# A change to a kernel

A Trainium2 kernel in raw Bass. Each change is traced through the code before it is run; then its result is given, and at the end why.

## The inputs

From the reference program:

~~~python
D_MODEL = 2048
BATCH = 1
SEQ = 256
DEPTH = 1
CHUNK = 64
EPS = 1e-5
SSD_EXPAND = 2
SSD_D_INNER = SSD_EXPAND * D_MODEL
SSD_HEAD_DIM = 64
SSD_HEADS = SSD_D_INNER // SSD_HEAD_DIM
SSD_GROUPS = 8
SSD_HEADS_PER_GROUP = SSD_HEADS // SSD_GROUPS
SSD_STATE = 128
SSD_CONV = 4
SSD_CONV_DIM = SSD_D_INNER + 2 * SSD_GROUPS * SSD_STATE
MLA_HEADS = 16
MLA_Q_RANK = 512
MLA_KV_RANK = 512
MLA_NOPE = 128
MLA_ROPE = 64
MLA_V = 128
MLA_QK = MLA_NOPE + MLA_ROPE
ROPE_THETA = 10000.0
Q_BLOCK = 128
N_BRANCH = 2
PEER_HEADS = 8
PEER_N_KEYS = 128
PEER_EXPERTS = PEER_N_KEYS * PEER_N_KEYS
PEER_TOPK = 16
PEER_D_KEY = 256
PEER_HALF = PEER_D_KEY // 2
PEER_TOKEN_BLOCK = 128
DEEPNORM_ALPHA = (2 * DEPTH) ** 0.25
DEEPNORM_BETA = (8 * DEPTH) ** -0.25
IN_WIDTHS = (SSD_D_INNER, SSD_CONV_DIM, SSD_HEADS, MLA_Q_RANK, MLA_KV_RANK, MLA_ROPE, N_BRANCH * D_MODEL)
IN_DIM = sum(IN_WIDTHS)
IN_OFFSETS = tuple(int(v) for v in np.cumsum(IN_WIDTHS)[:-1])
~~~

The reference program's inputs, by name, type and shape:

~~~text
x: float32 [1, 256, 2048]
c: float32 [1, 2048]
positions: int32 [1, 256]
w_ada: float32 [1, 2048, 12288]
b_ada: float32 [1, 12288]
w_in: float32 [1, 2048, 15488]
b_gate: float32 [1, 4096]
conv_w: float32 [1, 4, 6144]
conv_b: float32 [1, 6144]
dt_bias: float32 [1, 64]
A_log: float32 [1, 64]
D_skip: float32 [1, 64]
ssd_norm_w: float32 [1, 4096]
w_ssd_out: float32 [1, 4096, 2048]
q_norm_w: float32 [1, 512]
w_uq: float32 [1, 512, 3072]
kv_norm_w: float32 [1, 512]
w_ukv: float32 [1, 512, 4096]
w_mla_out: float32 [1, 2048, 2048]
w_mix_out: float32 [1, 2048, 2048]
ln1_g: float32 [1, 2048]
ln1_b: float32 [1, 2048]
peer_w_q: float32 [1, 2048, 2048]
peer_keys_1: float32 [1, 128, 128]
peer_keys_2: float32 [1, 128, 128]
peer_u: float32 [1, 16384, 2048]
peer_v: float32 [1, 16384, 2048]
ln2_g: float32 [1, 2048]
ln2_b: float32 [1, 2048]
~~~

## The kernel

This version passes the check below. Parts that the changes do not touch are left out, as marked.

~~~python
import math
from contextlib import ExitStack
import numpy as np
import concourse.bass as bass
from concourse import mybir
F32 = mybir.dt.float32
F32R = mybir.dt.float32r
U32 = mybir.dt.uint32
I32 = mybir.dt.int32
ALU = mybir.AluOpType
ACT = mybir.ActivationFunctionType
AX_X = mybir.AxisListType.X
ds = bass.ds
P = 128
D = 2048
SEQ = 256
BLK = SEQ // P
DC = D // P
EPS = 1e-5
SSD_IN = 2 * D
HEADS = 64
HD = 64
GROUPS = 8
HG = HEADS // GROUPS
CONV_DIM = SSD_IN + 2 * GROUPS * P
CT = CONV_DIM // P
MLA_HEADS = 16
RANK = 512
RC = RANK // P
NOPE, ROPE, MV = 128, 64, 128
PEER_HEADS, KEYS, TOPK = 8, 128, 16
ALPHA = 2 ** 0.25
SCALE = (NOPE + ROPE) ** -0.5
W = 512
SBUF_START = 16384 - 32
QH, KVH = NOPE + ROPE, NOPE + MV
COL_Z = 0
COL_X = SSD_IN
COL_B = COL_X + SSD_IN
COL_C = COL_B + GROUPS * P
COL_DT = SSD_IN + CONV_DIM
COL_QA = COL_DT + HEADS
# ... lines 43 to 48 stand in the diff
COLS_T1, COLS_T2 = 120, 248
PC_CW = (0, 48, COLS_T1, COLS_T1 + 48)
PC_C, PC_QN, PC_KVN = 96, 112, 116
PC_NW, PC_CB, PC_BG, PC_ADA = COLS_T1 + 96, COLS_T2, COLS_T2 + 48, COLS_T2 + 80
COLS_ALL = 360
U_LOW = 0
U_ATT, N_ATT = 10, 8
U_MLA, N_MLA = 42, 8
U_SSD, N_SSD = 58, 20
U_G0, N_G0 = 138, 8
U_SO, N_SO = 154, 16
U_MIX, N_MIX = 186, 8
# ... lines 61 to 66 stand in the diff
    c[:, C_ID:C_ID + P] = np.eye(P)
    c[:, C_UP:C_UP + P] = r[:, None] <= r[None, :]
    c[:, C_ST:C_ST + P] = r[:, None] > r[None, :]
    c[:, C_ONE:C_ONE + P] = 1.0
    c[0, C_MK + 192:C_MK + 256] = -1e30
    c[0, C_MQ:C_MQ + 64] = 1.0
    c[:, C_IOTA:C_IOTA + TOPK] = np.arange(TOPK)
    c[:, C_FREQ:C_FREQ + 32] = (10000.0 ** (-np.arange(0, ROPE, 2) / ROPE)).astype(np.float32)
    c[:, C_EPS] = EPS
    return c
class Steps:
    def __init__(self, eng, sem):
        self.eng, self.sem, self.n, self.trips = eng, sem, 0, 0
    def step(self, ins):
        self.n += 1
        ins.then_inc(self.sem, 1)
    def wait(self, but=0):
        self.eng.wait_ge(self.sem, self.trips + self.n - but)
    def link(self, ins):
        self.step(ins)
        self.wait()
    def enter(self, i, per, first=0):
        self.trips, self.per, self.at = i * per - first * per, per, self.n
# ... lines 90 to 92 left out
def build(nc, a, out, stop="all"):
    ctx = ExitStack()
    with ctx:
        KB = 1024
        def at(name, offset, shape, dt=F32):
            return nc.alloc_sbuf_tensor_at(name, shape, dt, offset=SBUF_START + int(offset))
        small = [160]
        def sm(name, shape, dt=F32):
# ... lines 101 to 104 left out
        def sem(name):
            return ctx.enter_context(nc.semaphore(name))
        con = sm("con", [P, C_ALL])
        cols = sm("cols", [P, COLS_ALL])
        csil = sm("csil", [P, DC])
        adacol = sm("adacol", [P, 2 * DC])
        dtb = sm("dtb", [P, HEADS])
        anegA = sm("anegA", [P, HEADS])
        dskip = sm("dskip", [P, HEADS])
# ... lines 114 to 117 left out
        cos2 = sm("cos2", [P, BLK, ROPE])
        sin2 = sm("sin2", [P, BLK, ROPE])
        keysT = sm("keysT", [P, 2, KEYS])
        st = sm("st", [P, 64])
        acc = sm("acc", [P, 2, W])
# ... lines 123 to 129 left out
        h_hi = at("h_hi", 78 * KB, [P, DC, SEQ], F32R)
        h_lo = at("h_lo", 94 * KB, [P, DC, SEQ], F32R)
# ... lines 132 to 136 left out
        xnT = at("xnT", 142 * KB, [P, DC, SEQ])
        oT = at("oT", 126 * KB, [P, DC, SEQ])
        cqT_hi = at("cqT_hi", 142 * KB, [P, RC, SEQ], F32R)
        cqT_lo = at("cqT_lo", 146 * KB, [P, RC, SEQ], F32R)
        ckT_hi = at("ckT_hi", 150 * KB, [P, RC, SEQ], F32R)
        ckT_lo = at("ckT_lo", 154 * KB, [P, RC, SEQ], F32R)
        yT = at("yT", 126 * KB, [P, 2 * DC, SEQ])
        yT_lo = at("yT_lo", 126 * KB, [P, 2 * DC, SEQ], F32R)
        mx_hi = at("mx_hi", 126 * KB, [P, DC, SEQ], F32R)
        mx_lo = at("mx_lo", 142 * KB, [P, DC, SEQ], F32R)
# ... lines 147 to 152 stand in the diff
        krows = at("krows", 160 * KB, [P, 2, KEYS])
        posi = at("posi", 161 * KB, [P, BLK], I32)
        posf = at("posf", 161 * KB + 32, [P, BLK])
        ang = at("ang", 161 * KB + 64, [P, BLK, 32])
        turn = at("turn", 161 * KB + 512, [P, BLK, 32])
        angs = at("angs", 162 * KB, [P, 2, BLK, 32])
        cn = at("cn", 158 * KB, [P, BLK, RANK])
        junk = at("junk", 162 * KB, [P, RANK])
        sp = [at(f"sp{j}", 166 * KB + 512 * j, [P, BLK, HEADS]) for j in range(6)]
        krt = at("krt", 170 * KB, [P, BLK, ROPE])
        krs = at("krs", 170 * KB + 512, [P, BLK, ROPE])
# ... lines 164 to 223 left out
        ps = ctx.enter_context(nc.psum_tensor("ps", [P, 2, 2, W], F32))
        aux = ctx.enter_context(nc.psum_tensor("aux", [P, 4, W], F32))
        auxf = aux[:, :, :].rearrange("p b n -> p (b n)")
        psf = ps[:, :, :, :].rearrange("p a b n -> p (a b n)")
        raw_full = [sem(f"raw_full{j}") for j in range(4)]
        hi_ready = sem("hi_ready")
        lo_ready = sem("lo_ready")
        pe_used = sem("pe_used")
        params_in = sem("params_in")
# ... lines 233 to 238 stand in the diff
        ada2_used = sem("ada2_used")
        ada3_full = [sem(f"ada3_full{j}") for j in range(2)]
# ... lines 241 to 248 left out
        c_ready = sem("c_ready")
        x_normed = sem("x_normed")
        x_turned = sem("x_turned")
        xT_ready = sem("xT_ready")
        angles_ready = sem("angles_ready")
        sines_ready = sem("sines_ready")
        h_full = sem("h_full")
        h_hi_ready = sem("h_hi_ready")
        h_ready = sem("h_ready")
# ... lines 258 to 261 left out
        cn_split = sem("cn_split")
# ... lines 263 to 341 left out
        held = sem("held")
        dve_step = sem("dve_step")
# ... lines 344 to 355 stand in the diff
        def on(phase):
            return order.index(phase) <= upto
        last_unit = {"setup": U_LOW, "low": U_ATT, "att": U_MLA, "mla": U_SSD, "ssd": U_G0, "g0": U_SO,
                     "so": U_MIX, "mix": U_WQ, "h2": U_WQ, "wq": U_END, "all": U_END}[stop]
# ... lines 360 to 363 left out
        def _(sp_):
            def load(base, j, i, per, src):
                n = base + j
                sp_.wait_ge(lo_ready, i * per + (n + 1))
                sp_.sem_inc(held, 1)
                kcs, width = src.shape[1:]
                dst = raw[:, n % 4, :, 0:width] if kcs == 4 else \
                    raw[:, n % 4].rearrange("p a b -> p (a b)")[:, 0:kcs * width].rearrange(
                        "p (kc n) -> p kc n", kc=kcs)
# ... lines 373 to 461 stand in the diff
                    sp_.dma_start(out[0, b * P:(b + 1) * P, :], fin[:, :]).then_inc(out_done, 16)
                sp_.wait_ge(out_done, 16 * BLK)
        @block.tensor
        def _(pe):
            mm = nc.tensor.matmul
            def wait_unit(base, j, i, per):
                pe.wait_ge(lo_ready, i * per + (base + j + 5))
            def token_unit(base, j, i, per, x_hi, x_lo, k0, klast, outs, width=W, kcs=4, used=True):
                wait_unit(base, j, i, per)
                n = (base + j) % 2
                hi, lo = whi[:, n], wlo[:, n]
                if kcs != 4:
                    hi, lo = (w.rearrange("p a b -> p (a b)")[:, 0:kcs * width].rearrange(
                        "p (kc n) -> p kc n", kc=kcs) for w in (hi, lo))
                for kc in range(kcs):
                    k = k0 + kc
                    for b in range(BLK):
                        t = slice(b * P, b * P + P)
                        mm(outs[b], x_hi[:, k, t], hi[:, kc, 0:width], start=(k == 0), stop=False)
                        mm(outs[b], x_lo[:, k, t], hi[:, kc, 0:width], start=False, stop=False)
                        last = mm(outs[b], x_hi[:, k, t], lo[:, kc, 0:width], start=False, stop=(k == klast))
                if used:
                    last.then_inc(pe_used, 1)
            def channel_unit(base, j, i, per, x_hi, x_lo, k0, klast, tiles, kcs=4, used=True, width=P):
                wait_unit(base, j, i, per)
                n = (base + j) % 2
                hi, lo = whi[:, n], wlo[:, n]
                if kcs != 4:
                    hi, lo = (w.rearrange("p a b -> p (a b)")[:, 0:kcs * width].rearrange(
# ... lines 491 to 502 left out
            pe.sem_inc(pe_used, 2)
            pe.sem_inc(diff_done, 2)
            pe.sem_inc(acc_summed, 2)
            pe.wait_ge(params_in, 16 * 18)
            for j, (first, n) in enumerate(((0, COLS_T1), (COLS_T1, P), (COLS_T2, COLS_ALL - COLS_T2))):
                last = nc.tensor.transpose(aux[:, 0, first:first + n], rows[0:n, j, :], ident[0:n, 0:n])
            last.then_inc(rows_turned, 1)
# ... lines 510 to 515 stand in the diff
                if r >= 2:
                    pe.wait_ge(xT_ready, r - 1)
# ... lines 518 to 534 stand in the diff
                    pe.wait_ge(cn_ready, s + 1)
                    for t in range(RC):
                        for b in range(BLK):
                            last = nc.tensor.transpose(
# ... lines 539 to 557 stand in the diff
                        last = nc.tensor.transpose(aux[:, b, 64 * k:64 * k + 64], dk[:, k, b * P:b * P + P],
                                                   ident[0:64, 0:64])
# ... lines 560 to 565 left out
            if on("att"):
                pe.wait_ge(cn_split, 2)
# ... lines 568 to 762 left out
        def _(act):
            F = nc.scalar.activation
            S = Steps(act, act_step)
            def hi(base, j, i, per, cols_=W):
                n = base + j
                act.wait_ge(raw_full[n % 4], full_count(base, j, i, per))
                act.wait_ge(pe_used, i * per + (n + 1))
                F(whi[:, n % 2, :, 0:cols_], raw[:, n % 4, :, 0:cols_], ACT.Copy).then_inc(hi_ready, 1)
            def hi_flat(base, j, i, per, count):
                n = base + j
                act.wait_ge(raw_full[n % 4], full_count(base, j, i, per))
                act.wait_ge(pe_used, i * per + (n + 1))
                F(whi[:, n % 2].rearrange("p a b -> p (a b)")[:, 0:count],
                  raw[:, n % 4].rearrange("p a b -> p (a b)")[:, 0:count], ACT.Copy).then_inc(hi_ready, 1)
            def slab_done(base, j, i, per):
                act.wait_ge(pe_used, i * per + (base + j + 3))
            def root(dst, src, scale):
                F(dst, src, ACT.Sqrt, bias=con[:, C_EPS:C_EPS + 1], scale=scale).then_inc(std_ready, 1)
# ... lines 781 to 786 stand in the diff
            F(anegA[:, :], anegA[:, :], ACT.Exp).then_inc(neg_a, 1)
            for b in range(BLK):
                norm_root(b + 1)
# ... lines 790 to 806 stand in the diff
                        if s or b:
                            act.wait_ge(sumsq_ready, 2 * s + b)
                        F(junk[:, :], ps[:, s, b, :], ACT.Square, accum_out=st[:, 32 + 2 * s + b:33 + 2 * s + b])\
# ... lines 810 to 812 left out
                def split_cn(s, norm_col, dst):
                    act.wait_ge(cn_turned, s + 1)
# ... lines 815 to 831 stand in the diff
                    hi(U_ATT, k, 0, 0)
                    if k == 0:
                        split_cn(1, PC_KVN, ckT_hi)
# ... lines 835 to 837 left out
                F(kpeT[:, :], aux[:, 3, 0:SEQ], ACT.Copy).then_inc(kpe_read, 1)
            act.sem_inc(row_stored, 16)
            def ada2_bias(slab):
                act.wait_ge(row_stored, slab * 16 + 16)
                nc.scalar.dma_start(adarow[:, :], a["b_ada"][:, ds(slab * W + ADA1 * W, W)]).then_inc(bias_in, 16)
            def ada2_store(slab):
                act.wait_ge(row_ready, slab + 2)
                nc.scalar.dma_start(ada_rows[:, ds(slab * W, W)], adarow[:, :]).then_inc(row_stored, 16)
            if on("att"):
                with act.Fori(0, 4) as i:
# ... lines 848 to 852 left out
                    F(qr[:, :, :, :].rearrange("p b h n -> p (b h n)"), ps[:, 0, 0, :], ACT.Copy).then_inc(qr_copied, 1)
# ... lines 854 to 1035 left out
        def _(dve):
# ... lines 1037 to 1039 left out
            def lo(base, j, i, per, cols_=W):
                n = base + j
                dve.wait_ge(hi_ready, i * per + (n + 1))
                V.tensor_tensor(wlo[:, n % 2, :, 0:cols_], raw[:, n % 4, :, 0:cols_],
                                whi[:, n % 2, :, 0:cols_].bitcast(F32), ALU.subtract).then_inc(lo_ready, 1)
            def lo_flat(base, j, i, per, count):
# ... lines 1046 to 1048 left out
                V.tensor_tensor(flat(wlo[:, n % 2]), flat(raw[:, n % 4]), flat(whi[:, n % 2]).bitcast(F32),
                                ALU.subtract).then_inc(lo_ready, 1)
            def slab_done(base, j, i, per):
                dve.wait_ge(pe_used, i * per + (base + j + 3))
# ... lines 1053 to 1061 left out
            def normalise(dst, src, number):
                stats(src)
                moments()
# ... lines 1065 to 1071 stand in the diff
            dve.sem_inc(row_used, ROWS)
            dve.wait_ge(rows_turned, 1)
# ... lines 1074 to 1080 stand in the diff
                    if k == 0:
                        last = V.tensor_scalar(acc_, tile[:, kc, :], csil[:, k:k + 1], None, ALU.mult)
                    else:
                        last = V.scalar_tensor_tensor(acc_, tile[:, kc, :], csil[:, k:k + 1], acc_, ALU.mult, ALU.add)
# ... lines 1085 to 1104 stand in the diff
            S.wait()
            c1 = 6.28125
            c2 = float(np.float32(np.round((2 * math.pi - c1) * 2 ** 21) / 2 ** 21))
            c3 = float(np.float32(2 * math.pi - c1 - c2))
            for k in range(2):
                link(V.tensor_scalar(turn[:, :, :], ang[:, :, :], 1 / (2 * math.pi), 0.25 * k, ALU.mult, ALU.add))
                link(V.tensor_scalar(turn[:, :, :], turn[:, :, :], 12582912.0, None, ALU.add))
                link(V.tensor_scalar(turn[:, :, :], turn[:, :, :], 12582912.0, None, ALU.subtract))
                src = ang
                for c in (c1, c2, c3):
                    link(V.scalar_tensor_tensor(angs[:, k], turn[:, :, :], -c, src[:, :, :] if src is ang else src,
                                                ALU.mult, ALU.add))
                    src = angs[:, k]
# ... lines 1118 to 1147 stand in the diff
                        dve.wait_ge(ada3_full[e], (slab - ADA_SSD) * 64 + 16 * (q + 1))
                    else:
                        dve.wait_ge(ada2_full[j % 4], slab * 32 + 16 * (j // 4 + 1))
# ... lines 1151 to 1161 stand in the diff
                    rsqrt(st[:, 36 + 2 * s:38 + 2 * s], s + 3)
                    if s:
                        dve.wait_ge(cn_turned, s)
                    for b in range(BLK):
                        last = V.tensor_scalar(cn[:, b, :], ps[:, s, b, :], st[:, 36 + 2 * s + b:37 + 2 * s + b],
                                               None, ALU.mult)
                        S.step(last) if b == 0 else last.then_inc(cn_ready, 1)
                def split_cn(s, norm_col, dst_hi, dst_lo):
                    for t in range(RC):
                        dve.wait_ge(cn_hi_ready, RC * s + (t | 1) + 1)
                        last = V.scalar_tensor_tensor(
                            dst_lo[:, t, :], auxf[:, 1024 * s + t * SEQ:1024 * s + (t + 1) * SEQ],
# ... lines 1174 to 1190 stand in the diff
                dve.wait_ge(dk_turned, 2)
                bc = dtb[:, :].unsqueeze(1).broadcast_to([P, BLK, HEADS])
                link(V.tensor_tensor(sp[0][:, :, :], aux[:, 0:2, 0:HEADS], bc, ALU.add))
                link(V.tensor_scalar(sp[1][:, :, :], sp[0][:, :, :], -1.0, None, ALU.mult))
                V.tensor_tensor(sp[2][:, :, :], sp[0][:, :, :], sp[1][:, :, :], ALU.min).then_inc(sp_x, 1)
                dve.wait_ge(sines_ready, 4)
                S.step(V.tensor_tensor(krt[:, :, :], aux[:, 0:2, 64:128], cos2[:, :, :], ALU.mult))
                V.tensor_tensor(krs[:, :, :], aux[:, 0:2, 64:128], sin2[:, :, :], ALU.mult).then_inc(b_free, 1)
                dve.wait_ge(b_free, 1)
                S.wait()
                for e in range(2):
                    S.step(V.tensor_tensor(kpe2[:, :, e, 0:32], krt[:, :, 0:32], krs[:, :, 32:64], ALU.subtract))
                    last = V.tensor_tensor(kpe2[:, :, e, 32:64], krs[:, :, 0:32], krt[:, :, 32:64], ALU.add)
                    S.step(last) if e == 0 else last.then_inc(kpe_ready, 1)
# ... lines 1205 to 1268 left out
            if on("mla"):
# ... lines 1270 to 1274 left out
                with dve.Fori(0, 2) as i:
                    S.enter(i, 4 + 2 * (DC - 1))
                    for s in range(2):
                        slab = i * 2 + (ADA_MLA + s)
# ... lines 1279 to 1288 left out
            if on("ssd"):
                SSD_STEPS = 25 + DC - 1
                def ssd_pair(i, first):
                    for g in range(2):
                        u = 10 * g
                        grp = i * 2 + g
                        slab = grp + ADA_SSD
# ... lines 1296 to 1495 left out
            if on("all"):
                dve.wait_ge(ln2_in, 32)
                dve.wait_ge(qT_a, 4)
                for b in range(BLK):
# ... lines 1500 to 1539 left out
                    V.tensor_tensor(fin[:, :], fin[:, :], ln2[:, 1, :], ALU.add).then_inc(fin_ready, 1)
        @block.gpsimd
        def _(pool):
            G = nc.gpsimd
            S = Steps(pool, pool_step)
            def ada2(slab, q, in_ssd=False):
                for e in range(2):
                    j = 2 * q + e
                    if in_ssd:
                        pool.wait_ge(ada3_used, (slab - ADA_SSD) * 8 + (j + 1))
# ... lines 1550 to 1556 stand in the diff
                with pool.Fori(0, 8 if on("mla") else 4) as i:
                    for q in range(4):
                        ada2(i, q)
            if on("ssd"):
                pool.wait_ge(ada2_used, 4 + 8 * ADA_SSD)
                pool.wait_ge(decay_ready, 1)
                pool.wait_ge(params_in, 16 * 18)
                pool.wait_ge(pe_used, U_SSD + 2)
# ... lines 1565 to 1594 left out
            if on("mix"):
# ... lines 1596 to 1603 left out
                for k, n in enumerate(("ln1_g", "ln1_b")):
                    G.dma_start(ln1[:, k, :], a[n].broadcast_to([P, D])).then_inc(res_in, 16)
            if on("h2"):
                pool.wait_ge(ada_in_ready, 16 * 4)
                G.tensor_scalar(scale2, scale2, 1.0, None, ALU.add).then_inc(scale_plus, 1)
            if on("all"):
                pool.wait_ge(h2_ready, BLK)
                for k, n in enumerate(("ln2_g", "ln2_b")):
                    G.dma_start(ln2[:, k, :], a[n].broadcast_to([P, D])).then_inc(ln2_in, 16)
                for b in range(BLK):
                    base = b * PEER_HEADS * 2 * TOPK
                    def pair(i):
                        for k in range(2):
                            pool.wait_ge(expert_ready, i * 2 + (PEER_HEADS * b + k + 1))
                            for s, table in enumerate(("peer_u", "peer_v")):
                                for e in range(TOPK):
                                    r = base + (2 * k + s) * TOPK + e
                                    if b == 0 and r in (0, 1):
                                        pool.wait_ge(lo_ready, U_END + 3 + r)
# ... lines 1623 to 1625 left out
                                    pool.sem_inc(held, 1)
                                    G.indirect_dma_start(
                                        out=rrow[:, r % ROWS, :], out_offset=None, in_=a[table][0],
                                        in_offset=bass.IndirectOffsetOnAxis(ap=eid[:, k, e:e + 1], axis=0))\
                                        .then_inc(row_full[r % ROWS], 16)
# ... lines 1631 to 1646 stand in the diff
    build(nc, aps, out)
    result = run_bass_kernel_spmd(nc, [arrays], core_ids=[0])
    return result.results[0]["out"]
~~~

## The check

Each version is built for the chip and then run in the instruction-level simulator with its race detector on. The run must end, and the outputs must be finite and agree with the reference within bounds. A version can fail by a data race, a semaphore race, a deadlock, NaN or inf, wrong values, a read of memory that it has not written, or a refusal by the build. The simulator fills memory that was never written with NaN and refuses most reads of bytes that still belong to an earlier tile. The race detector takes semaphore waits and drains, with what follows from them, as order. Queue order serves between TensorE's matmuls and transposes, except in the row-tile case below; on another engine it does not order a compute instruction's write after an earlier compute instruction's read, whatever the distance. It also counts as data races, when nothing orders them, two engines on one PSUM bank and 32-partition quadrant, reads included; two matmuls from different row tiles of one tiling mode into one bank and quadrant; and two Pool instructions in which different Q7 cores both read or both write the same 16 partitions, the cores being counted from each operand's start partition. A wait on an engine's compute instruction covers its earlier compute instructions. Most reads of SBUF or PSUM bytes last written under another tensor's name are refused, padding included.

## Change 1, to the kernel above

~~~diff
--- before.py
+++ after.py
@@ -43,6 +43,8 @@
 COL_KVA = COL_QA + RANK
 COL_KR = COL_KVA + RANK
 COL_G = COL_KR + ROPE
+COL_END = COL_G + 2 * D
+S_Z, S_X, S_LOW, S_G = 0, 8, 16, 18
 C_ID, C_UP, C_ST, C_ONE, C_MK, C_MQ, C_IOTA, C_FREQ = 0, 128, 256, 384, 512, 768, 896, 912
 C_EPS = 944
 C_ALL = 945
@@ -61,6 +63,7 @@
 U_WQ, N_WQ = 202, 8
 U_END = 218
 ADA1, ADA_MLA, ADA_SSD, ADA_ALL = 8, 4, 8, 16
+QUARTERS, ADA_V = 4, 7
 def constants():
     c = np.zeros((P, C_ALL), np.float32)
     r = np.arange(P)
@@ -147,6 +150,7 @@
         h2_hi = at("h2_hi", 126 * KB, [P, DC, SEQ], F32R)
         h2_lo = at("h2_lo", 142 * KB, [P, DC, SEQ], F32R)
         ada_in = at("ada_in", 174 * KB, [P, 4, 4, W])
+        ada1_acc = at("ada1_acc", 110 * KB, [P, 2, 2 * W])
         ada2_in = at("ada2_in", 190 * KB, [P, 4, 2, W])
         adarow = at("adarow", 206 * KB, [1, W])
         rows = at("rows", 158 * KB, [P, 3, P])
@@ -233,6 +237,7 @@
         x_loaded = sem("x_loaded")
         ada_full = [sem(f"ada_full{j}") for j in range(4)]
         ada_used = sem("ada_used")
+        ada_pe_used = sem("ada_pe_used")
         acc_ready = sem("acc_ready")
         acc_summed = sem("acc_summed")
         ada2_full = [sem(f"ada2_full{j}") for j in range(4)]
@@ -344,12 +349,8 @@
         act_step = sem("act_step")
         pool_step = sem("pool_step")
         probe_done = sem("probe_done")
-        def kview(w):
-            return w[0].rearrange("(kc p) n -> p kc n", p=P)
-        w_ada, w_in = kview(a["w_ada"]), kview(a["w_in"])
-        w_uq, w_ukv = kview(a["w_uq"]), kview(a["w_ukv"])
-        w_so, w_mo = kview(a["w_ssd_out"]), kview(a["w_mla_out"])
-        w_mix, w_pq = kview(a["w_mix_out"]), kview(a["peer_w_q"])
+        def unit(name, u, kcs=4):
+            return a[name][ds(u * P, P), :].rearrange("p (kc n) -> p kc n", kc=kcs)
         ada_rows = nc.dram_tensor("ada_rows", (1, ADA_ALL * W), F32, kind="Internal").ap()
         order = ["setup", "low", "att", "mla", "ssd", "g0", "so", "mix", "h2", "wq", "all"]
         upto = order.index(stop)
@@ -373,89 +374,69 @@
                 sp_.dma_start(dst, src).then_inc(raw_full[n % 4], 16)
             def small_in(dst, src):
                 sp_.dma_start(dst, src).then_inc(params_in, 16)
-            def rowsof(ap, first, n):
-                return ap.rearrange("a (r p) -> (a r) p", p=P)[first:first + n, :]
-            small_in(rows[PC_C:PC_C + DC, 0, :], rowsof(a["c"], 0, DC))
-            for j in range(4):
-                small_in(rows[48 * (j % 2):48 * (j % 2) + 48, j // 2, :], rowsof(a["conv_w"][0], j * CT, CT))
-            small_in(rows[PC_QN:PC_QN + RC, 0, :], rowsof(a["q_norm_w"], 0, RC))
-            small_in(rows[PC_KVN:PC_KVN + RC, 0, :], rowsof(a["kv_norm_w"], 0, RC))
-            small_in(rows[96:96 + 2 * DC, 1, :], rowsof(a["ssd_norm_w"], 0, 2 * DC))
-            small_in(rows[0:CT, 2, :], rowsof(a["conv_b"], 0, CT))
-            small_in(rows[CT:CT + 2 * DC, 2, :], rowsof(a["b_gate"], 0, 2 * DC))
-            small_in(rows[CT + 2 * DC:CT + 4 * DC, 2, :], rowsof(a["b_ada"], 0, 2 * DC))
             small_in(con[:, :], a["consts"])
-            small_in(krows[:, 0, :], a["peer_keys_1"][0])
-            small_in(krows[:, 1, :], a["peer_keys_2"][0])
-            with nc.allow_non_contiguous_dma(reason="256 positions, one for each token"):
-                small_in(posi[:, :], a["positions"].rearrange("b (t p) -> p (b t)", p=P))
-            small_in(dtb[:, :], a["dt_bias"].broadcast_to([P, HEADS]))
-            small_in(anegA[:, :], a["A_log"].broadcast_to([P, HEADS]))
-            small_in(dskip[:, :], a["D_skip"].broadcast_to([P, HEADS]))
-            def ada1_unit(i, u):
-                sp_.wait_ge(ada_used, i * 8 + (u + 1))
-                sp_.sem_inc(held, 1)
-                sp_.dma_start(ada_in[:, u % 4], w_ada[:, 4 * (u % 4):4 * (u % 4) + 4, ds(i * 2 * W + (u // 4) * W, W)])\
-                    .then_inc(ada_full[u % 4], 16)
-            for u in range(4):
-                ada1_unit(0, u)
             for b in range(BLK):
                 sp_.dma_start(x_in[:, b, :], a["x"][0, b * P:(b + 1) * P, :]).then_inc(x_loaded, 16)
-            for u in range(4, 8):
-                ada1_unit(0, u)
-            with sp_.Fori(1, 4) as i:
-                for u in range(8):
-                    ada1_unit(i, u)
+            def ada1_chunk(q, j):
+                n = 8 * q + j
+                if n >= 4:
+                    q0, j0 = divmod(n - 4, 8)
+                    if j0 < ADA_V:
+                        sp_.wait_ge(ada_used, q0 * ADA_V + j0 + 1)
+                    else:
+                        sp_.wait_ge(ada_pe_used, q0 * (8 - ADA_V) + j0 - ADA_V + 1)
+                sp_.dma_start(ada_in[:, n % 4], unit("p_ada1", n)).then_inc(ada_full[n % 4], 16)
+            for q in range(QUARTERS):
+                for j in range(8):
+                    ada1_chunk(q, j)
+                    if q and j == 0:
+                        for s in range(2):
+                            load(U_LOW, 2 * (q - 1) + s, 0, 0, unit("p_in", S_LOW * 4 + 4 * s + q - 1))
             if on("low"):
-                for s, col in enumerate((COL_QA, COL_KVA)):
-                    for q in range(4):
-                        load(U_LOW, 4 * s + q, 0, 0, w_in[:, 4 * q:4 * q + 4, col:col + W])
-                for k, col in enumerate((COL_DT, COL_KR)):
-                    load(U_LOW, 8 + k, 0, 0, w_in[:, :, col:col + 64])
+                for s in range(2):
+                    load(U_LOW, 6 + s, 0, 0, unit("p_in", S_LOW * 4 + 4 * s + 3))
+                for k in range(2):
+                    load(U_LOW, 8 + k, 0, 0, unit("p_dk", k, DC))
             if on("att"):
                 with sp_.Fori(0, 4) as i:
                     for k in range(2):
-                        load(U_ATT, k, i, N_ATT, w_uq[:, :, ds(i * 4 * QH + k * 2 * QH, 2 * QH)])
+                        load(U_ATT, k, i, N_ATT, unit("p_uq", i * 2 + k))
                     for k in range(2):
-                        load(U_ATT, 2 + k, i, N_ATT, w_ukv[:, :, ds(i * 4 * KVH + k * 2 * KVH, 2 * KVH)])
+                        load(U_ATT, 2 + k, i, N_ATT, unit("p_ukv", i * 2 + k))
                     for q in range(4):
-                        load(U_ATT, 4 + q, i, N_ATT, w_in[:, 4 * q:4 * q + 4, ds(i * W + (COL_G + D), W)])
+                        load(U_ATT, 4 + q, i, N_ATT, unit("p_in", i * 4 + ((S_G + 4) * 4 + q)))
             if on("mla"):
                 with sp_.Fori(0, 2) as i:
                     for u in range(8):
-                        load(U_MLA, u, i, N_MLA, w_mo[:, 4 * (u % 4):4 * (u % 4) + 4, ds(i * 2 * W + (u // 4) * W, W)])
+                        load(U_MLA, u, i, N_MLA, unit("p_mo", i * 8 + u))
             if on("ssd"):
                 with sp_.Fori(0, 4) as i:
                     for g in range(2):
                         for q in range(4):
-                            load(U_SSD, 10 * g + q, i, N_SSD,
-                                 w_in[:, 4 * q:4 * q + 4, ds(i * 2 * W + (COL_X + g * W), W)])
-                        for k, col in enumerate((COL_B, COL_C)):
-                            load(U_SSD, 10 * g + 4 + k, i, N_SSD, w_in[:, :, ds(i * 2 * P + (col + g * P), P)])
+                            load(U_SSD, 10 * g + q, i, N_SSD, unit("p_in", i * 8 + ((S_X + g) * 4 + q)))
+                        for k in range(2):
+                            load(U_SSD, 10 * g + 4 + k, i, N_SSD, unit("p_bc", i * 2 + (GROUPS * k + g), DC))
                         for q in range(4):
-                            load(U_SSD, 10 * g + 6 + q, i, N_SSD,
-                                 w_in[:, 4 * q:4 * q + 4, ds(i * 2 * W + (COL_Z + g * W), W)])
+                            load(U_SSD, 10 * g + 6 + q, i, N_SSD, unit("p_in", i * 8 + ((S_Z + g) * 4 + q)))
             if on("g0"):
                 with sp_.Fori(0, 2) as i:
                     for u in range(8):
-                        load(U_G0, u, i, N_G0,
-                             w_in[:, 4 * (u % 4):4 * (u % 4) + 4, ds(i * 2 * W + COL_G + (u // 4) * W, W)])
+                        load(U_G0, u, i, N_G0, unit("p_in", i * 8 + (S_G * 4 + u)))
             if on("so"):
                 with sp_.Fori(0, 2) as i:
                     for u in range(16):
-                        load(U_SO, u, i, N_SO,
-                             w_so[:, 4 * (u % 8):4 * (u % 8) + 4, ds(i * 2 * W + (u // 8) * W, W)])
+                        load(U_SO, u, i, N_SO, unit("p_so", i * 16 + u))
             if on("mix"):
                 with sp_.Fori(0, 2) as i:
                     for u in range(8):
-                        load(U_MIX, u, i, N_MIX, w_mix[:, 4 * (u % 4):4 * (u % 4) + 4, ds(i * 2 * W + (u // 4) * W, W)])
+                        load(U_MIX, u, i, N_MIX, unit("p_mix", i * 8 + u))
             if on("wq"):
                 with sp_.Fori(0, 2) as i:
                     for u in range(8):
-                        load(U_WQ, u, i, N_WQ, w_pq[:, 4 * (u % 4):4 * (u % 4) + 4, ds(i * 2 * W + (u // 4) * W, W)])
+                        load(U_WQ, u, i, N_WQ, unit("p_pq", i * 8 + u))
             if not on("wq"):
                 for k in range(2):
-                    load(last_unit, k, 0, 0, w_in[:, 0:4, 0:W])
+                    load(last_unit, k, 0, 0, unit("p_in", k))
             if on("all"):
                 for b in range(BLK):
                     sp_.wait_ge(fin_ready, b + 1)
@@ -510,6 +491,25 @@
             for j in range(2):
                 last = nc.tensor.transpose(aux[:, 1, j * P:j * P + P], krows[:, j, :], ident)
             last.then_inc(rows_turned, 1)
+            ada_sum = aux[:, 3, :]
+            def ada1_rest(q):
+                for j in range(ADA_V, 8):
+                    n = 8 * q + j
+                    pe.wait_ge(ada_full[n % 4], 16 * (n // 4 + 1))
+                    for kc in range(2):
+                        for t in range(8):
+                            c = t * P
+                            last = mm(ada_sum[:, 8 * q + t:8 * q + t + 1],
+                                      ada_in[:, n % 4].rearrange("p a b -> p (a b)")[:, 2 * W * kc + c:2 * W * kc + c + P],
+                                      csil[:, 2 * j + kc:2 * j + kc + 1], start=(j == ADA_V and kc == 0 and t == 0),
+                                      stop=False, skip_group_check=True)
+                    last.then_inc(ada_pe_used, 1)
+            def ada1_sums(q):
+                pe.wait_ge(acc_ready, q + 1)
+                for t in range(8):
+                    last = mm(ada_sum[:, 8 * q + t:8 * q + t + 1], ada1_acc[:, q % 2, t * P:t * P + P],
+                              con[:, C_ONE:C_ONE + 1], start=False, stop=True, skip_group_check=True)
+                last.then_inc(acc_summed, 1)
             pe.wait_ge(x_normed, BLK)
             pe.wait_ge(cols_ready, 2)
             for r in range(4):
@@ -518,17 +518,14 @@
                 for k in range(4):
                     for b in range(BLK):
                         last = nc.tensor.transpose(
-                            aux[:, 2 * (r % 2) + k // 2, (k % 2) * SEQ + b * P:(k % 2) * SEQ + b * P + P],
+                            ps[:, r % 2, k // 2, (k % 2) * SEQ + b * P:(k % 2) * SEQ + b * P + P],
                             x_in[:, b, (4 * r + k) * P:(4 * r + k) * P + P], ident)
                 last.then_inc(x_turned, 1)
-            for k in range(ADA1):
-                pe.wait_ge(acc_ready, k + 1)
-                for t in range(4):
-                    last = mm(ps[:, 1, 1, 4 * k + t:4 * k + t + 1], acc[:, k % 2, t * P:t * P + P],
-                              con[:, C_ONE:C_ONE + 1], start=True, stop=True)
-                last.then_inc(acc_summed, 1)
+            pe.wait_ge(c_ready, 1)
+            ada1_rest(0)
+            ada1_sums(0)
             def sum_slab(bank, k, slab):
-                pe.wait_ge(acc_ready, ADA1 + 1 + slab)
+                pe.wait_ge(acc_ready, QUARTERS + 1 + slab)
                 mm(bank[0:1, :], con[:, C_ONE:C_ONE + 1], acc[:, k, :], start=True, stop=True).then_inc(acc_summed, 1)
             if on("low"):
                 def turn_cn(s):
@@ -539,19 +536,18 @@
                                 aux[:, 2 * s + t // 2, (t % 2) * SEQ + b * P:(t % 2) * SEQ + b * P + P],
                                 cn[:, b, t * P:t * P + P], ident)
                     last.then_inc(cn_turned, 1)
-                for s in range(2):
-                    for q in range(4):
-                        if s == 0:
-                            pe.wait_ge(h_ready, q + 1)
-                        token_unit(U_LOW, 4 * s + q, 0, 0, h_hi, h_lo, 4 * q, DC - 1,
+                for q in range(QUARTERS):
+                    pe.wait_ge(h_ready, q + 1)
+                    for s in range(2):
+                        token_unit(U_LOW, 2 * q + s, 0, 0, h_hi, h_lo, 4 * q, DC - 1,
                                    [ps[:, s, b, :] for b in range(BLK)])
-                        if (s, q) == (1, 2):
-                            turn_cn(0)
+                    if q + 1 < QUARTERS:
+                        ada1_rest(q + 1)
+                        ada1_sums(q + 1)
                 for k in range(2):
                     channel_unit(U_LOW, 8 + k, 0, 0, h_hi, h_lo, 0, DC - 1,
                                  [(ps[0:64, 0, k, 0:SEQ], 0, True)], kcs=DC, width=64)
-                    if k == 0:
-                        turn_cn(1)
+                    turn_cn(k)
                 for k in range(2):
                     pe.wait_ge(dk_copied, k + 1)
                     for b in range(BLK):
@@ -781,6 +777,26 @@
             def norm_root(number, b=0):
                 act.wait_ge(var_ready, number)
                 root(st[:, 46 + 4 * b:47 + 4 * b], st[:, 45 + 4 * b:46 + 4 * b], 1.0)
+            def small_in(dst, src):
+                nc.scalar.dma_start(dst, src).then_inc(params_in, 16)
+            def rowsof(ap, first, n):
+                return ap.rearrange("a (r p) -> (a r) p", p=P)[first:first + n, :]
+            small_in(rows[PC_C:PC_C + DC, 0, :], rowsof(a["c"], 0, DC))
+            for j in range(4):
+                small_in(rows[48 * (j % 2):48 * (j % 2) + 48, j // 2, :], rowsof(a["conv_w"][0], j * CT, CT))
+            small_in(rows[PC_QN:PC_QN + RC, 0, :], rowsof(a["q_norm_w"], 0, RC))
+            small_in(rows[PC_KVN:PC_KVN + RC, 0, :], rowsof(a["kv_norm_w"], 0, RC))
+            small_in(rows[96:96 + 2 * DC, 1, :], rowsof(a["ssd_norm_w"], 0, 2 * DC))
+            small_in(rows[0:CT, 2, :], rowsof(a["conv_b"], 0, CT))
+            small_in(rows[CT:CT + 2 * DC, 2, :], rowsof(a["b_gate"], 0, 2 * DC))
+            small_in(rows[CT + 2 * DC:CT + 4 * DC, 2, :], rowsof(a["b_ada"], 0, 2 * DC))
+            small_in(krows[:, 0, :], a["peer_keys_1"][0])
+            small_in(krows[:, 1, :], a["peer_keys_2"][0])
+            with nc.allow_non_contiguous_dma(reason="256 positions, one for each token"):
+                small_in(posi[:, :], a["positions"].rearrange("b (t p) -> p (b t)", p=P))
+            small_in(dtb[:, :], a["dt_bias"].broadcast_to([P, HEADS]))
+            small_in(anegA[:, :], a["A_log"].broadcast_to([P, HEADS]))
+            small_in(dskip[:, :], a["D_skip"].broadcast_to([P, HEADS]))
             act.wait_ge(cols_ready, 1)
             F(csil[:, :], cols[:, PC_C:PC_C + DC], ACT.Silu).then_inc(c_ready, 1)
             act.wait_ge(params_in, 16 * 18)
@@ -790,17 +806,12 @@
             for r in range(4):
                 act.wait_ge(x_turned, r + 1)
                 F(xnT[:, 4 * r:4 * r + 4, :].rearrange("p k t -> p (k t)"),
-                  auxf[:, 1024 * (r % 2):1024 * (r % 2) + 1024], ACT.Copy).then_inc(xT_ready, 1)
-            act.wait_ge(angles_ready, 1)
-            for k, tab_ in enumerate((sin2, cos2)):
-                for e in range(2):
-                    last = F(tab_[:, :, 32 * e:32 * e + 32], angs[:, k], ACT.Sin)
-                    last.then_inc(sines_ready, 1)
-            for u in range(2):
-                hi(U_LOW, u, 0, 0)
-            for q in range(4):
+                  psf[:, 1024 * (r % 2):1024 * (r % 2) + 1024], ACT.Copy).then_inc(xT_ready, 1)
+            for q in range(QUARTERS):
                 act.wait_ge(h_full, q + 1)
                 F(h_hi[:, 4 * q:4 * q + 4, :], xnT[:, 4 * q:4 * q + 4, :], ACT.Copy).then_inc(h_hi_ready, 1)
+                for s in range(2):
+                    hi(U_LOW, 2 * q + s, 0, 0)
             if on("low"):
                 def sumsq(s):
                     for b in range(BLK):
@@ -815,17 +826,17 @@
                     for t in range(RC):
                         F(dst[:, t, :], auxf[:, 1024 * s + t * SEQ:1024 * s + (t + 1) * SEQ], ACT.Copy,
                           scale=cols[:, norm_col + t:norm_col + t + 1]).then_inc(cn_hi_ready, 1)
-                for u in (2, 3, 4, 5):
-                    hi(U_LOW, u, 0, 0)
-                slab_done(U_LOW, 3, 0, 0)
+                slab_done(U_LOW, 6, 0, 0)
                 sumsq(0)
-                for u in (6, 7):
-                    hi(U_LOW, u, 0, 0)
                 hi_flat(U_LOW, 8, 0, 0, DC * 64)
-                split_cn(0, PC_QN, cqT_hi)
-                hi_flat(U_LOW, 9, 0, 0, DC * 64)
                 slab_done(U_LOW, 7, 0, 0)
                 sumsq(1)
+                hi_flat(U_LOW, 9, 0, 0, DC * 64)
+                act.wait_ge(angles_ready, 1)
+                for k, tab_ in enumerate((sin2, cos2)):
+                    for e in range(2):
+                        F(tab_[:, :, 32 * e:32 * e + 32], angs[:, k], ACT.Sin).then_inc(sines_ready, 1)
+                split_cn(0, PC_QN, cqT_hi)
                 for k in range(2):
                     slab_done(U_LOW, 8 + k, 0, 0)
                     F(dk[:, k, :], ps[0:64, 0, k, 0:SEQ], ACT.Copy).then_inc(dk_copied, 1)
@@ -1065,7 +1076,6 @@
                 rsqrt(st[:, 46:47], number)
                 return V.tensor_scalar(dst, src, st[:, 44:45], st[:, 46:47], ALU.subtract, ALU.mult)
             dve.sem_inc(lo_ready, 4)
-            dve.sem_inc(ada_used, 4)
             dve.sem_inc(ada2_used, 4)
             dve.sem_inc(ada3_used, 2)
             dve.sem_inc(row_ready, 1)
@@ -1074,7 +1084,6 @@
             V.tensor_copy(cols[:, :], aux[:, 0, 0:COLS_ALL]).then_inc(cols_ready, 1)
             dve.wait_ge(rows_turned, 2)
             V.tensor_copy(keysT[:, :, :].rearrange("p a b -> p (a b)"), aux[:, 1, 0:2 * KEYS]).then_inc(cols_ready, 1)
-            dve.wait_ge(c_ready, 1)
             def ada_rows_in(acc_, tile, k0, count, used=None):
                 for kc in range(count):
                     k = k0 + kc
@@ -1085,20 +1094,56 @@
                     if k < DC - 1:
                         link(last)
                 return last
-            def ada1_slab(k):
-                dve.wait_ge(acc_summed, k + 1)
-                for q in range(4):
-                    dve.wait_ge(ada_full[q], 16 * (k + 1))
-                    last = ada_rows_in(acc[:, k % 2, :], ada_in[:, q], 4 * q, 4)
-                    if q < 3:
+            def ada1_chunks(q, first, end):
+                if first == 0:
+                    dve.wait_ge(acc_summed, q + 1)
+                for j in range(first, end):
+                    n = 8 * q + j
+                    dve.wait_ge(ada_full[n % 4], 16 * (n // 4 + 1))
+                    tile = ada_in[:, n % 4].rearrange("p a b -> p (a b)")
+                    acc_ = ada1_acc[:, q % 2, :]
+                    for kc in range(2):
+                        k = 2 * j + kc
+                        src = tile[:, 2 * W * kc:2 * W * kc + 2 * W]
+                        if k == 0:
+                            last = V.tensor_scalar(acc_, src, csil[:, k:k + 1], None, ALU.mult)
+                        else:
+                            last = V.scalar_tensor_tensor(acc_, src, csil[:, k:k + 1], acc_, ALU.mult, ALU.add)
+                        if kc == 0:
+                            link(last)
+                    if j < ADA_V - 1:
+                        last.then_inc(ada_used, 1)
+                        dve.wait_ge(ada_used, q * ADA_V + j + 1)
+                    else:
+                        last.then_inc(acc_ready, 1)
+                        dve.wait_ge(acc_ready, q + 1)
                         dve.sem_inc(ada_used, 1)
-                last.then_inc(acc_ready, 1)
-                dve.wait_ge(acc_ready, k + 1)
-                dve.sem_inc(ada_used, 1)
-            ada1_slab(0)
+            def h_quarter(q):
+                dve.wait_ge(acc_summed, q + 3)
+                link(V.tensor_tensor(adacol[:, 4 * q:4 * q + 4], aux[:, 3, 8 * q:8 * q + 4],
+                                     cols[:, PC_ADA + 4 * q:PC_ADA + 4 * q + 4], ALU.add))
+                link(V.scalar_tensor_tensor(adacol[:, DC + 4 * q:DC + 4 * q + 4], aux[:, 3, 8 * q + 4:8 * q + 8], 1.0,
+                                            cols[:, PC_ADA + DC + 4 * q:PC_ADA + DC + 4 * q + 4], ALU.add, ALU.add))
+                dve.wait_ge(xT_ready, q + 1)
+                for k in range(4 * q, 4 * q + 4):
+                    last = V.tensor_scalar(xnT[:, k, :], xnT[:, k, :], adacol[:, DC + k:DC + k + 1],
+                                           adacol[:, k:k + 1], ALU.mult, ALU.add)
+                    S.step(last) if k % 4 < 3 else last.then_inc(h_full, 1)
+                dve.wait_ge(h_hi_ready, q + 1)
+                V.tensor_tensor(h_lo[:, 4 * q:4 * q + 4, :], xnT[:, 4 * q:4 * q + 4, :],
+                                h_hi[:, 4 * q:4 * q + 4, :].bitcast(F32), ALU.subtract).then_inc(h_ready, 1)
+                for s in range(2):
+                    lo(U_LOW, 2 * q + s, 0, 0)
             dve.wait_ge(x_loaded, 16 * BLK)
             for b in range(BLK):
                 normalise(x_in[:, b, :], x_in[:, b, :], b + 1).then_inc(x_normed, 1)
+            dve.wait_ge(c_ready, 1)
+            ada1_chunks(0, 0, ADA_V)
+            for q in range(1, QUARTERS):
+                ada1_chunks(q, 0, 3)
+                h_quarter(q - 1)
+                ada1_chunks(q, 3, ADA_V)
+            h_quarter(QUARTERS - 1)
             link(V.tensor_copy(posf[:, :], posi[:, :]))
             for b in range(BLK):
                 S.step(V.tensor_scalar(ang[:, b, :], con[:, C_FREQ:C_FREQ + 32], posf[:, b:b + 1], None, ALU.mult))
@@ -1118,30 +1163,9 @@
                 link(V.tensor_scalar(angs[:, k], angs[:, k], k * math.pi / 2, 3.1415925, ALU.add, ALU.min))
                 last = V.tensor_scalar(angs[:, k], angs[:, k], -3.1415925, None, ALU.max)
                 S.step(last) if k == 0 else last.then_inc(angles_ready, 1)
-            for k in range(1, ADA1):
-                ada1_slab(k)
-            dve.wait_ge(acc_summed, ADA1 + 2)
-            link(V.tensor_tensor(adacol[:, :], ps[:, 1, 1, 0:2 * DC], cols[:, PC_ADA:PC_ADA + 2 * DC], ALU.add))
-            link(V.tensor_scalar(adacol[:, DC:2 * DC], adacol[:, DC:2 * DC], 1.0, None, ALU.add))
-            dve.wait_ge(xT_ready, 4)
-            def h_low_part(q):
-                dve.wait_ge(h_hi_ready, q + 1)
-                V.tensor_tensor(h_lo[:, 4 * q:4 * q + 4, :], xnT[:, 4 * q:4 * q + 4, :],
-                                h_hi[:, 4 * q:4 * q + 4, :].bitcast(F32), ALU.subtract).then_inc(h_ready, 1)
-            for q in range(4):
-                for k in range(4 * q, 4 * q + 4):
-                    last = V.tensor_scalar(xnT[:, k, :], xnT[:, k, :], adacol[:, DC + k:DC + k + 1],
-                                           adacol[:, k:k + 1], ALU.mult, ALU.add)
-                    S.step(last) if k % 4 < 3 else last.then_inc(h_full, 1)
-                if q:
-                    h_low_part(q - 1)
-                if q == 1:
-                    lo(U_LOW, 0, 0, 0)
-            h_low_part(3)
-            lo(U_LOW, 1, 0, 0)
             def ada2(slab, q, in_ssd=False):
                 if q == 0:
-                    dve.wait_ge(acc_summed, slab + (ADA1 + 2))
+                    dve.wait_ge(acc_summed, slab + (QUARTERS + 2))
                 for e in range(2):
                     j = 2 * q + e
                     if in_ssd:
@@ -1151,11 +1175,11 @@
                     last = ada_rows_in(acc[:, 0, :], ada2_in[:, 2 + e if in_ssd else j % 4], 4 * q + 2 * e, 2)
                     if j == 7:
                         last.then_inc(acc_ready, 1)
-                        dve.wait_ge(acc_ready, slab + (ADA1 + 1))
+                        dve.wait_ge(acc_ready, slab + (QUARTERS + 1))
                     dve.sem_inc(ada3_used if in_ssd else ada2_used, 1)
             def ada2_row(bank, slab):
                 dve.wait_ge(bias_in, slab * 16 + 16)
-                dve.wait_ge(acc_summed, slab + (ADA1 + 3))
+                dve.wait_ge(acc_summed, slab + (QUARTERS + 3))
                 V.tensor_tensor(adarow[:, :], bank[0:1, :], adarow[:, :], ALU.add).then_inc(row_ready, 1)
             if on("low"):
                 def rms(s):
@@ -1174,17 +1198,13 @@
                             cols[:, norm_col + t:norm_col + t + 1], dst_hi[:, t, :].bitcast(F32),
                             ALU.mult, ALU.subtract)
                         S.step(last) if t < RC - 1 else last.then_inc(cn_split, 1)
-                for u in (2, 3, 4, 5):
-                    lo(U_LOW, u, 0, 0)
-                slab_done(U_LOW, 3, 0, 0)
+                slab_done(U_LOW, 6, 0, 0)
                 rms(0)
-                for u in (6, 7):
-                    lo(U_LOW, u, 0, 0)
                 lo_flat(U_LOW, 8, 0, 0, DC * 64)
-                split_cn(0, PC_QN, cqT_hi, cqT_lo)
                 lo_flat(U_LOW, 9, 0, 0, DC * 64)
                 slab_done(U_LOW, 7, 0, 0)
                 rms(1)
+                split_cn(0, PC_QN, cqT_hi, cqT_lo)
                 lo(U_ATT, 0, 0, 0)
                 split_cn(1, PC_KVN, ckT_hi, ckT_lo)
                 lo(U_ATT, 1, 0, 0)
@@ -1550,7 +1570,7 @@
                     else:
                         pool.wait_ge(ada2_used, slab * 8 + (j + 1))
                     G.dma_start(ada2_in[:, 2 + e if in_ssd else j % 4],
-                                w_ada[:, 2 * j:2 * j + 2, ds(slab * W + ADA1 * W, W)])\
+                                unit("p_ada", slab * 4 + q)[:, 2 * e:2 * e + 2, :])\
                         .then_inc(ada3_full[e] if in_ssd else ada2_full[j % 4], 16)
             if on("att"):
                 pool.wait_ge(lo_ready, 5)
@@ -1631,16 +1651,31 @@
                     with pool.Fori(0, 4) as i:
                         pair(i)
     return nc
-INPUTS = ("x", "c", "positions", "w_ada", "b_ada", "w_in", "b_gate", "conv_w", "conv_b", "dt_bias", "A_log", "D_skip",
-          "ssd_norm_w", "w_ssd_out", "q_norm_w", "w_uq", "kv_norm_w", "w_ukv", "w_mla_out", "w_mix_out",
-          "ln1_g", "ln1_b", "peer_w_q", "peer_keys_1", "peer_keys_2", "peer_u", "peer_v", "ln2_g", "ln2_b")
+INPUTS = ("x", "c", "positions", "b_ada", "b_gate", "conv_w", "conv_b", "dt_bias", "A_log", "D_skip",
+          "ssd_norm_w", "q_norm_w", "kv_norm_w", "ln1_g", "ln1_b", "peer_keys_1", "peer_keys_2",
+          "peer_u", "peer_v", "ln2_g", "ln2_b")
+def packed(w, width=W, kcs=4):
+    k, n = w.shape
+    w = w.reshape(k // (kcs * P), kcs, P, n // width, width).transpose(3, 0, 2, 1, 4)
+    return np.ascontiguousarray(w).reshape(-1, kcs * width)
+def weights(inputs):
+    w = {n: np.asarray(inputs[n])[0] for n in ("w_ada", "w_in", "w_uq", "w_ukv", "w_ssd_out", "w_mla_out",
+                                               "w_mix_out", "peer_w_q")}
+    w_in = w["w_in"]
+    wide = np.concatenate([w_in[:, COL_Z:COL_B], w_in[:, COL_QA:COL_KR], w_in[:, COL_G:COL_END]], axis=1)
+    narrow = np.concatenate([w_in[:, COL_DT:COL_QA], w_in[:, COL_KR:COL_G]], axis=1)
+    first = w["w_ada"][:, :2 * D].reshape(D, 2, QUARTERS, W).transpose(0, 2, 1, 3).reshape(D, 2 * D)
+    return {"p_ada1": packed(first, 2 * W, 2), "p_ada": packed(w["w_ada"][:, 2 * D:]), "p_in": packed(wide), "p_bc": packed(w_in[:, COL_B:COL_DT], P, DC),
+            "p_dk": packed(narrow, 64, DC), "p_uq": packed(w["w_uq"], 2 * QH), "p_ukv": packed(w["w_ukv"], 2 * KVH),
+            "p_so": packed(w["w_ssd_out"]), "p_mo": packed(w["w_mla_out"]), "p_mix": packed(w["w_mix_out"]),
+            "p_pq": packed(w["peer_w_q"])}
 def kernel(**inputs):
     import concourse.bacc as bacc
     from concourse.bass_utils import run_bass_kernel_spmd
     nc = bacc.Bacc("TRN2", target_bir_lowering=False, num_devices=1)
     arrays, aps = {}, {}
-    for name in INPUTS + ("consts",):
-        x = constants() if name == "consts" else np.ascontiguousarray(inputs[name])
+    laid = {name: np.ascontiguousarray(inputs[name]) for name in INPUTS} | weights(inputs) | {"consts": constants()}
+    for name, x in laid.items():
         arrays[f"in_{name}"] = x
         aps[name] = nc.dram_tensor(f"in_{name}", x.shape, mybir.dt.from_np(x.dtype), kind="ExternalInput").ap()
     out = nc.dram_tensor("out", (1, SEQ, D), F32, kind="ExternalOutput").ap()
~~~

### Trace

1. The diff, hunk by hunk.
 - Constants: `COL_END`, `S_*`, `QUARTERS, ADA_V = 4, 7`.
 - SBUF: `ada1_acc` at 110 KB, [P, 2, 1024] F32, 8 KiB.
 - Semaphore `ada_pe_used`; `kview` becomes `unit` over packed DRAM weights.
 - SP queue: small inputs move to ACT; `ada1_chunk` runs over 32 chunks in four `ada_in` slots; U_LOW loads are interleaved with them.
 - PE: `ada1_rest`/`ada1_sums` write aux bank 3; x transposes move from aux to `ps`; U_LOW order becomes quarter by quarter; `turn_cn` moves.
 - ACT: the small DMAs arrive; h copies and `hi` are interleaved; the `Sin` block moves to after `sumsq(1)`.
 - DVE: `ada1_chunks` and `h_quarter`; the angle chain now follows `h_quarter(3)`; the low block is reordered.
 - Pool: `ada2` source; host: `packed` and `weights`.

2. Packing. `wide` holds Z (slabs 0-7), X (8-15), QA and KVA (16, 17) and G (18-25), matching `S_Z, S_X, S_LOW, S_G`. `packed` orders rows by slab, then k block, then partition, so unit = 4*slab + q. `unit("p_in", S_LOW * 4 + 4 * s + q - 1)` gives 64..66 for s=0, with q-1 as k block. `p_bc` has B at 0-7 and C at 8-15, reached by `GROUPS * k + g`. `p_ada1` has four slabs of 1024 columns and eight two-k chunks each: n = 8q + j. These agree.

3. `params_in`: the 17 ACT DMAs (11 rows, two keys, posi, three broadcasts) and `con` make 18, the count in `16 * 18`. Only the full total is waited on, so mixed queues do no harm.

4. Chunk slots. Chunk n reuses the slot of n-4. n=4 waits `ada_used` 1; n=11 reuses chunk 7 (q0=0, j0=7) and waits `ada_pe_used` 1; n=31 reuses chunk 27 and waits 3*7+4=25. DVE raises `ada_used` once for each of seven chunks a quarter: six by instruction, the seventh by `sem_inc` after `dve.wait_ge(acc_ready, q + 1)`. PE raises `ada_pe_used` once after chunk 7. Each slot has its own `ada_full`. Closed.

5. Do the sums in aux bank 3 lose bits? In each quarter `start=True` occurs only at j=7, kc=0, t=0. By the Trainium skill's PSUM page it clears the bank's bits, not data. Columns 8q+1..8q+7 are then overwritten by kc=0 and accumulated by kc=1, then by `ada1_sums`. Earlier quarters are complete and keep their data.
 Does PE touch the bank while DVE reads? `h_quarter(q)` reads it after `acc_summed` q+3 (2 initial + q+1), and PE starts `ada1_rest(q+1)` only after `pe.wait_ge(h_ready, q + 1)`, raised at the end of those reads. Closed.

6. `ada1_acc` reuse: `dve.wait_ge(acc_summed, q + 1)` at q=2 asks 3, so sum 0 is done. Its bytes 110-118 KB begin where `h_lo` ends; the buffers declared in the omitted lines cannot be checked.

7. Transposes in `ps`: could PE's first U_LOW unit overwrite `ps[:, 0]` before ACT copies r=2? `h_quarter(0)` asks only `xT_ready` 1, but also `h_hi_ready` 1, which ACT raises after all four copies. That wait covers them, and `h_ready` carries it to PE. Closed.

8. Is there a cycle between SP, DVE and PE? At q=3, SP loads units 4 and 5 wait for `lo_ready` 5 and 6, produced at the end of `h_quarter(0)`. That needs chunks through 10 and PE's chunk 7, all issued earlier. `h_quarter(1)` needs chunk 15, whose slot follows chunk 11, used by `ada1_chunks(1, 3, ADA_V)` just before. `h_quarter(2)` needs chunks 24-26; the loads between 24 and 25 are already satisfied. Units 6 and 7 ask `lo_ready` 7, 8, from `h_quarter(1)`. No cycle.

9. End of low. `slab_done(6)` asks `pe_used` 9 = 2+7, so unit 6 (s=0, q=3) is complete. `slab_done(7)` asks 10. `rms(0)` precedes `lo_flat(8)`, whose `lo_ready` 13 gates the channel unit that overwrites `ps[0:64, 0, 0]`. `rms(1)` needs `cn_turned` 1, which comes after channel unit 8 and needs no later DVE step. No deadlock.

10. The moved `Sin` block: which bytes does it read? `angs = at("angs", 162 * KB, [P, 2, BLK, 32])` covers 512 bytes from 162 KB. `junk = at("junk", 162 * KB, [P, RANK])` covers 2048 bytes from the same address. `sumsq` writes `junk` through `F(junk[:, :], ps[:, s, b, :], ACT.Square, ...)`.
 Before, ACT waited for `angles_ready` and ran the sines ahead of any `sumsq`. Now the order is `sumsq(0)`, `sumsq(1)`, `act.wait_ge(angles_ready, 1)`, `Sin`.

11. Is DVE's writing of `angs` ordered against the first `junk` write? DVE runs `h_quarter(3)`, ending in `lo` of units 6 and 7, and only then `posf`, `ang`, `turn` and `angs`. ACT reaches `sumsq(0)` after `slab_done(U_LOW, 6, 0, 0)`. PE's unit 6 waits `lo_ready` 6+5 = 11, that is 4 initial plus units 0..6. The chain therefore covers DVE only up to `lo` of unit 6. ACT's own `hi` of unit 7 is ahead of that on DVE as well.
 The first Square (s=0, b=0) skips its wait, as `if s or b` is false. Nothing before it waits for `angles_ready` or a later DVE step. The writes of `angs` and `junk` on 162 KB are unordered, on two engines.

12. Does schedule luck help? If DVE finishes the angles first, Square still overwrites them without a wait. If Square comes first, DVE's writes have no wait on it either. `rms(0)` waits for sums only after the angle chain. The pair is therefore unordered on every schedule. Even with an order, `Sin` would normally find squares, last written as `junk`, in place of angles: a refused read, later on.

13. Other overlaps: `cn` (158-162 KB) covers `posi`, `ang` and `turn`, but `rms(0)` runs on DVE after the linked chain has consumed them. `cqT_hi` over `xnT` is written after `cn_turned`, well after `h_ready` 4. No second fault in printed lines.

14. The new pipeline's counts, PSUM sums and packing hold. The fault is the moved `Sin` block, leaving `angs` live while `junk` reuses its address. The unordered DVE and ACT writes are met at `sumsq(0)`; the refused or wrong `Sin` read comes later. Forecast: a data race in SBUF at 162 KB.

Verdict before the run: it fails with a data race (chance of passing: 4 in 100).

### Result

The version failed with a data race.

~~~text
RaceCondition: Single-core race (core 0)
WRITE(ada2_in_88) without proper synchronization with prior op WRITE(ada_in_86) that updates ada_full2 to 64, but this WRITE only waited on ada_full2 >= 48. Both are SDMA packets (numbered per (queue, engine) ring, over the whole run, in the order their producers registered them): prior is packets on HWDGE queue of SP (qSPDynamicHW) engines 0,1,2,3,4,5,6,7,8,9,10,11,12,13,14,15 (#19 on engine 0); current is packets on SWDGE queue 0 (qPoolDynamic) engines 0,1,2,3,4,5,6,7,8,9,10,11,12,13,14,15 (#0 on engine 0): different DMA queues, and nothing but a waited semaphore orders packets across queues [cut]
Prior Instruction I-202 :  SP DMACopy wait:S[ada_used]>=10 out=[dt.float32@ada_in_86_set+4096:[[8192, 128], [1, 2048]]] in=[dt.float32@in_p_ada1_set+3670016:[[2048, 128], [1, 2048]]] queue=qSPDynamicHW mode=Copy oob_is_err=True cce_op=AluOpType.bypass single_packet=False ant_dge_precooked=True  update:S[ada_full2]+=16
Current Instruction I-12553 :  PL DMACopy out=[dt.float32@ada2_in_88_set:[[4096, 128], [1, 1024]], R64[Pool_bcreg0_lo:Pool_bcreg0_hi]] in=[dt.float32@in_p_ada_set:R[Pool_tmp_12551][[2048, 128], [1, 1024]], R64[Pool_bcreg0_lo:Pool_bcreg0_hi]] queue=qPoolDynamic mode=Copy oob_is_err=True cce_op=AluOpType.bypass single_packet=False ant_dge_precooked=False  update:S[ada2_full0]+=16
~~~

## Trying a fix

`ada_in` spans 174-206 KB and `ada2_in` 190-206 KB, so slots 2 and 3 share bytes. I-202 is chunk 14: it waits `ada_used` 10 and takes `ada_full2` to 64. Pool's I-12553 follows `pool.wait_ge(lo_ready, 5)`, the `lo` of unit 0, which `h_quarter(0)` now raises mid-stream. Unit 6's `lo`, count 11, follows the last chunk's uses. The message is cut after the queues. The same lost order shows twice more. Steps 10 and 11 give `angs`/`junk`: the sines must precede `sumsq(0)`, with a wait on them because ACT order does not cover write after read. DVE's `split_cn(0, ...)` now follows `lo_flat` of unit 9, so PE's `dk` transposes into aux banks 0 and 1 no longer wait for its reads; `cn_split` 1 supplies that order.

~~~diff
--- before.py
+++ after.py
@@ -550,4 +550,5 @@
                     turn_cn(k)
                 for k in range(2):
+                    pe.wait_ge(cn_split, 1)
                     pe.wait_ge(dk_copied, k + 1)
                     for b in range(BLK):
@@ -827,4 +828,9 @@
                         F(dst[:, t, :], auxf[:, 1024 * s + t * SEQ:1024 * s + (t + 1) * SEQ], ACT.Copy,
                           scale=cols[:, norm_col + t:norm_col + t + 1]).then_inc(cn_hi_ready, 1)
+                act.wait_ge(angles_ready, 1)
+                for k, tab_ in enumerate((sin2, cos2)):
+                    for e in range(2):
+                        F(tab_[:, :, 32 * e:32 * e + 32], angs[:, k], ACT.Sin).then_inc(sines_ready, 1)
+                act.wait_ge(sines_ready, 4)
                 slab_done(U_LOW, 6, 0, 0)
                 sumsq(0)
@@ -833,8 +839,4 @@
                 sumsq(1)
                 hi_flat(U_LOW, 9, 0, 0, DC * 64)
-                act.wait_ge(angles_ready, 1)
-                for k, tab_ in enumerate((sin2, cos2)):
-                    for e in range(2):
-                        F(tab_[:, :, 32 * e:32 * e + 32], angs[:, k], ACT.Sin).then_inc(sines_ready, 1)
                 split_cn(0, PC_QN, cqT_hi)
                 for k in range(2):
@@ -1574,5 +1576,5 @@
                         .then_inc(ada3_full[e] if in_ssd else ada2_full[j % 4], 16)
             if on("att"):
-                pool.wait_ge(lo_ready, 5)
+                pool.wait_ge(lo_ready, 11)
                 with pool.Fori(0, 8 if on("mla") else 4) as i:
                     for q in range(4):
~~~

Count 11 follows `acc_summed` 6, hence PE's chunk 31 and all DVE chunk reads. The angle chain needs nothing from ACT after `hi` of unit 7, and DVE's first split needs only `cn_turned` and ACT's copies, both issued before PE's new wait, so no cycle appears. The main risk is a further fault in left-out lines, above all other tensors on 110-118 KB or remaining counts tied to the old order; the printed counts agree. Chance of passing: 77 in 100.

The patched version passed the check.

The pass bears out the patch as a whole, though the patched version was not run on a chip. Its three repairs each supply missing order, so it cures; none of the three was run alone. Given up are the sines' place behind `sumsq(1)`, since ACT now waits for the angle chain before `sumsq(0)`, and Pool's early start. Moving `angs` to bytes of its own would be another place to mend, but left-out lines hide which are free.

## Why change 1 failed

The deciding rule is in the message and the Trainium skill's DMA page: only a waited semaphore orders DMAs across queues. In the kernel before the change, `lo` of unit 0 came after every `ada1_slab`, so Pool's count of 5 implied a finished `ada_in`.

For `angs` and `junk`, the sines used to be issued before the `hi` copies whose counts led through PE to `sumsq(0)`. For the aux banks, `lo_flat` of unit 9 used to follow DVE's first split, and PE's unit 9 waited for it. The check counts two engines on one bank and quadrant as a race, reads included.

A chip would be harmed by the reported race too: either transfer can overwrite the other's weights before they are read. Corrupted values there: not run.

The trace in hindsight. Outcome reached by a wrong cause. Steps 10-12 decided it on `angs` and `junk`. By the printed lines that overlap is a real second fault, though this run stopped at another; the patched version keeps the addresses and orders the accesses.

Step 1 listed Pool's `ada2` only as a new source; step 4 followed the slots without it, so its "Closed" is false for slots 2 and 3.

Step 13, "No second fault in printed lines", is false: there is the Pool write, and DVE's `split_cn(0)` reads aux banks 0 and 1 with no order against PE's `dk` transposes.

Step 14, "The fault is the moved `Sin` block", is false: the Pool fill of `ada2_in` was reported first. Nor do its counts all hold, since Pool's count of 5 no longer covers `ada_in`. Neither result settles the other two races by itself.

To carry over. When a producer's increment is moved earlier, as `lo` of unit 0 was here, or work is moved behind an increment that it used to precede, as the sines and DVE's first split were, recheck every wait on that semaphore on all engines for what it used to imply, above all where two fixed-address buffers share bytes.
